# A change to a kernel

A Trainium2 kernel in raw Bass for eight cores. Each change is traced through the code before it is run; then its result is given, and at the end why.

## The inputs

From the reference program:

~~~python
D_MODEL = 2048
BATCH = 1
SEQ = 512
DEPTH = 2
N_A_LAYERS = DEPTH // 2
N_B_LAYERS = DEPTH - N_A_LAYERS
EPS = 1e-6
ROPE_THETA = 500000.0
Q_BLOCK = 128
NEG = -1e30
MLA_HEADS = 16
MLA_Q_LORA = 512
MLA_KV_LORA = 512
MLA_NOPE = 128
MLA_ROPE = 64
MLA_QK = MLA_NOPE + MLA_ROPE
MLA_V = 128
MLA_WIDTH = MLA_HEADS * MLA_V
MLA_IN = MLA_Q_LORA + MLA_KV_LORA + MLA_ROPE + MLA_WIDTH
SWA_HEADS = 32
SWA_KV_HEADS = 8
SWA_GROUP = SWA_HEADS // SWA_KV_HEADS
SWA_HEAD_DIM = 64
SWA_ROPE = SWA_HEAD_DIM // 4
SWA_WINDOW = 128
SWA_WIDTH = SWA_HEADS * SWA_HEAD_DIM
SWA_KV_WIDTH = SWA_KV_HEADS * SWA_HEAD_DIM
SWA_IN = 2 * SWA_WIDTH
kernel_name = 'yoco_mla_swa_sink_hybrid'
_drawn_inputs = setup_inputs
def setup_inputs(seed: int = 0) -> dict:
    key = jax.random.key(seed)
    ks = jax.random.split(key, 24)
    f32 = jnp.float32
    def w(k, shape, fan_in):
        return jax.random.normal(k, shape, f32) * (fan_in ** -0.5)
    def gain(k, shape):
        return 1.0 + 0.02 * jax.random.normal(k, shape, f32)
    nA, nB = N_A_LAYERS, N_B_LAYERS
    x = jax.random.normal(ks[0], (BATCH, SEQ, D_MODEL), f32)
    offsets = jax.random.randint(ks[1], (BATCH, 1), 0, 4096, dtype=jnp.int32)
    positions = offsets + jnp.arange(SEQ, dtype=jnp.int32)[None, :]
    return {
        'x': x,
        'positions': positions,
        'a_norm': gain(ks[2], (nA, D_MODEL)),
        'a_w_in': w(ks[3], (nA, D_MODEL, MLA_IN), D_MODEL),
        'a_q_latent_norm': gain(ks[4], (nA, MLA_Q_LORA)),
        'a_w_q_up': w(ks[5], (nA, MLA_Q_LORA, MLA_HEADS * MLA_QK), MLA_Q_LORA),
        'a_kv_latent_norm': gain(ks[6], (nA, MLA_KV_LORA)),
        'a_w_kv_up': w(ks[7], (nA, MLA_KV_LORA, MLA_HEADS * (MLA_NOPE + MLA_V)), MLA_KV_LORA),
        'a_q_head_norm': gain(ks[8], (nA, MLA_QK)),
        'a_k_head_norm': gain(ks[9], (nA, MLA_QK)),
        'a_w_o': w(ks[10], (nA, MLA_WIDTH, D_MODEL), MLA_WIDTH),
        'kv_norm': gain(ks[11], (D_MODEL,)),
        'kv_w': w(ks[12], (D_MODEL, 2 * SWA_KV_WIDTH), D_MODEL),
        'kv_k_head_norm': gain(ks[13], (SWA_HEAD_DIM,)),
        'b_norm': gain(ks[14], (nB, D_MODEL)),
        'b_w_in': w(ks[15], (nB, D_MODEL, SWA_IN), D_MODEL),
        'b_q_head_norm': gain(ks[16], (nB, SWA_HEAD_DIM)),
        'b_sinks': 0.5 * jax.random.normal(ks[17], (nB, SWA_HEADS), f32),
        'b_w_o': w(ks[18], (nB, SWA_WIDTH, D_MODEL), SWA_WIDTH),
    }
def setup_inputs(seed=0):
    import zlib
    import numpy as np
    out = dict(_drawn_inputs(seed))
    spreads = {}
    factors = {'a_norm': 8.0,
     'a_q_latent_norm': 8.0,
     'a_kv_latent_norm': 8.0,
     'a_q_head_norm': 8.0,
     'a_k_head_norm': 8.0,
     'kv_norm': 8.0,
     'kv_k_head_norm': 8.0,
     'b_norm': 8.0,
     'b_q_head_norm': 8.0,
     'b_sinks': 196.972}
    for name, (base, spread) in spreads.items():
        noise = np.random.default_rng([zlib.crc32(name.encode()), seed]).standard_normal(out[name].shape)
        drawn = base * np.exp(spread * noise) if base else spread * noise
        out[name] = __import__('jax').numpy.asarray(drawn.astype(out[name].dtype))
    for name, factor in factors.items():
        out[name] = (out[name] * factor).astype(out[name].dtype)
    return out
~~~

## The kernel

This version passes the check below. Parts that the changes do not touch are left out, as marked.

~~~python
from contextlib import ExitStack
import concourse.bass as bass
from concourse import mybir
import numpy as np
ALU = mybir.AluOpType
ACT = mybir.ActivationFunctionType
F32 = mybir.dt.float32
F32R = mybir.dt.float32r
BF16 = mybir.dt.bfloat16
I32 = mybir.dt.int32
AX_X = mybir.AxisListType.X
N_CORES = 8
P = 128
S = 512
D = 2048
KD = D // P
OWN = S // N_CORES
BAND = 128
WIN = OWN + BAND
HT = WIN // 2
# ... lines 21 to 25 left out
A_HEADS = 16
LORA = 512
KL = LORA // P
NOPE = 128
# ... lines 30 to 35 left out
A_GRP = 4
GROUPS_A = A_HEADS // A_GRP
TT = S // P
# ... lines 39 to 44 left out
PAIRS_B = B_HEADS // 2
QW = B_HEADS * HD
KW = B_KV * HD
NB = D // S
KVW_UNITS = 16
POOL_EVERY = 4
UW = 1024
G_RING = 3
Q_RING = 4
RING_A = 6
LAST_A = 2 * RING_A
RING_B = 10
RING = RING_B + LAST_A
AHEAD = 3
ARENA = 207 * 1024
C_IDENT, C_PERM, C_ONES, C_COS, C_SIN, C_STACK, C_INV, C_HEAD, C_PAIR, C_END = (
    0, 128, 256, 384, 512, 640, 704, 706, 850, 994)
G_A, G_KV, G_B, G_QA, G_KVA, G_QN, G_KN, G_QR, G_KR, G_SINK, G_BK, G_BQ, G_END = (
    0, 16, 32, 48, 52, 56, 57, 58, 59, 60, 76, 140, 204)
TAB = S + WIN
TAB_PARTS = 4
FREQS = ROPE // 2
# ... lines 67 to 73 stand in the diff
def head_of(i):
    return i - i // 3 - 1
def queries_after(j):
    u = j - 3 - (j > 9)
# ... lines 78 to 80 left out
def two_pi_parts():
    parts, rest = [], TWO_PI
    for _ in range(3):
        q = 2.0 ** (np.floor(np.log2(rest)) - 7)
        parts.append(float(np.floor(rest / q) * q))
        rest -= parts[-1]
    return parts + [float(np.float32(rest))]
class Plan:
    def __init__(self):
# ... lines 90 to 103 stand in the diff
            if queries_after(j):
                add("qup", 1)
        for g in range(GROUPS_A):
            add("kup", 2)
# ... lines 108 to 114 stand in the diff
            count += 1
            self.used.append(count)
        count = len(self.src)
        self.slot = [r % RING_A for r in range(count)]
        self.before = [r - RING_A if r >= RING_A else None for r in range(count)]
        self.loads = [16 * (r // RING_A + 1) for r in range(count)]
        self.plain, self.place = [], {}
        for i in range(KVW_UNITS):
            self.plain += [("kvw", i), ("bin", i)]
        self.plain += [("bin", i) for i in range(KVW_UNITS, 16 * NB)]
        self.plain += [("wob", i) for i in range(8 * NB)]
        for u, source in enumerate(self.plain):
# ... lines 127 to 138 stand in the diff
    plan = Plan()
    with ExitStack() as ctx:
        base = (nc.sbuf_base + 31) // 32 * 32
        ctx.enter_context(nc.sbuf_tensor("arena", [P, ARENA // 4], F32))
        def place(offset, *buffers):
            made = []
            for name, shape, dt in buffers:
                width = int(np.prod(shape[1:])) * (2 if dt == BF16 else 4)
                made.append(nc.alloc_sbuf_tensor_at(name, shape, dt, offset=base + offset))
                offset += (width + 31) // 32 * 32
            assert offset <= ARENA - 64, (buffers[-1][0], offset)
            return *made, offset
        (cst, ident_bf, mask_a, mask_b, gains, qgain, nsink, rq, qsum, mx, nmx, minus_half, mean_q, mean_k, ss_w, ss_k, factor,
         kr_mean, k_ss, k_mean, rk, den, rden, r1, cos_k, nsin_k,
         ssk, rkb, ssq, rqb, nmxb, denb, eskb, rdenb, high_a, raw_a, at_x) = place(
# ... lines 154 to 157 left out
            ("mean_q", [P, 2], F32), ("mean_k", [P, TT], F32), ("ss_w", [P, 2, 2], F32), ("ss_k", [P, TT, 2], F32), ("factor", [P, 4, TT], F32), ("kr_mean", [P, TT], F32),
# ... lines 159 to 162 left out
            ("high_a", [P, RING_A, UW], F32R), ("raw_a", [P, RING_A, UW], F32))
        low_a, _ = place(at_x - 4 * RING_A * UW, ("low_a", [P, RING_A, UW], F32R))
        ident, perm, ones = (cst[:, c:c + P] for c in (C_IDENT, C_PERM, C_ONES))
        stack = cst[:, C_STACK:C_INV]
        xk_hi, xk_lo, at_x1 = place(at_x, ("xk_hi", [P, KD, S], F32R), ("xk_lo", [P, KD, S], F32R))
        xk_raw, _ = place(at_x + 4 * KD * S, ("xk_raw", [P, KD, S], F32))
        qn, at_b, = place(at_x, ("qn", [P, A_HEADS, 2 * WIN], F32R))
        c_hi, c_lo, qr, v_tok, prob_t, end = place(
            at_b, ("c_hi", [P, KL, S], F32R), ("c_lo", [P, KL, S], F32R), ("qr", [P, A_HEADS, WIN], F32R),
            ("v_tok", [P, S // P, A_GRP * VD], F32), ("prob_t", [P, 4 * WIN], F32))
        assert end <= at_x1
        at_v = end - 4 * 4 * WIN - 4 * 4 * S
        raw_b, end = place(at_b, ("raw_b", [P, RING_B, UW], F32))
        assert end <= at_x1
        raw_c, _ = place(at_x - 8 * RING_A * UW, ("raw_c", [P, LAST_A, UW], F32))
        xq, at_t = place(at_x1, ("xq", [P, 2, KD, WIN], F32R))
        xq_raw, _ = place(at_x1 + 4 * KD * WIN, ("xq_raw", [P, KD, WIN], F32))
        kr_raw, kr0, krg, kr_t1, end = place(
            at_v, *((n, [P, S], F32) for n in ("kr_raw", "kr0", "krg", "kr_t1")))
        assert end <= at_x1
        k_hi, k_lo, k_tok, prob, end = place(
            at_x1, ("k_hi", [P, 2, S], F32R), ("k_lo", [P, 2, S], F32R), ("k_tok", [P, TT, A_GRP * NOPE], F32),
            ("prob", [P, 2, 2, S], F32))
        assert end <= at_t
        xkv, end = place(at_x1, ("xkv", [P, KD, WIN], F32))
        gate, cq_raw, at_th, = place(at_t, ("gate", [P, KD, WIN], F32), ("cq_raw", [P, KL, WIN], F32))
        sq_c, ckv, end = place(at_t, ("sq_c", [P, 2, S], F32), ("ckv", [P, KL, S], F32))
        assert end <= at_t + 4 * KD * WIN
        cq_sq, _ = place(at_th, ("cq_sq", [P, KL, WIN], F32))
# ... lines 192 to 201 stand in the diff
            ("rot", [P, 2, WIN], F32))
        k_sq, kr_h, kr_l, end = place(
            at_s + 4 * S, ("k_sq", [P, S], F32), ("kr_h", [P, 2, S], F32R), ("kr_l", [P, 2, S], F32R))
        pos_i, pos_f, angle, turn, red, fix, sines, cosines, end2 = place(
# ... lines 206 to 211 stand in the diff
            ("acc_own", [P, 2 * OWN], F32), ("kb_h", [P, B_KV, WIN], F32R), ("kb_l", [P, B_KV, WIN], F32R),
            ("kv_half", [P, KW], F32))
        v_b, kt, kt_sq, k_dup, kp, end = place(
            at_x, ("v_b", [P, 2, KW], F32), ("kt", [P, 2, KW], F32), ("kt_sq", [P, 2, KW], F32),
            ("k_dup", [P, 2, B_KV, 2, HD], F32), ("kp", [P, 4 * B_HEADS * BH], F32))
        assert end <= at_b
        pt_b, end = place(at_x + 4 * 2 * KW, ("pt_b", [P, PAIRS_B, 2, P], F32))
        assert end <= at_b
        qt, tmp_q, q_sq_b, q_st, end = place(
            at_t, ("qt", [P, QW], F32), ("tmp_q", [P, 2, S], F32), ("q_sq_b", [P, S], F32),
            ("q_st", [P, PAIRS_B, 2, OWN], F32R))
        assert end <= at_t + 2 * 4 * KD * WIN
        og_b, _ = place(at_t, ("og_b", [P, KD, OWN], F32))
        y, _ = place(at_t + 4 * (QW + 2 * S + S), ("y", [P, NB, S], F32))
        p_b, g_tmp, th_b, h_b, end = place(
            at_x1, ("p_b", [P, PAIRS_B, WIN], F32), ("g_tmp", [P, G_RING, S], F32), ("th_b", [P, S], F32),
            ("h_b", [P, S], F32))
        assert end <= at_t
        bank = [ctx.enter_context(nc.psum_tensor(f"bank{n}", [P, S], F32)) for n in range(8)]
        def sem(name):
            return ctx.enter_context(nc.semaphore(name))
        ld = [sem(f"ld{n}") for n in range(RING_A)]
        ld_b = [sem(f"ld_b{n}") for n in range(RING)]
        s_used_b = sem("s_used_b")
        s_pos, s_cst, s_gains, s_masks, s_store = (sem(n) for n in (
            "s_pos", "s_cst", "s_gains", "s_masks", "s_store"))
# ... lines 238 to 244 stand in the diff
            "s_sum", "s_mean", "s_pow", "s_diag", "s_spread", "s_rq"))
        s_cqsq, s_cqn, s_cqh, s_cql = (sem(n) for n in ("s_cqsq", "s_cqn", "s_cqh", "s_cql"))
        s_sqc, s_cn, s_ch, s_cl = (sem(n) for n in ("s_sqc", "s_cn", "s_ch", "s_cl"))
        s_gm, s_th, s_gate = sem("s_gm"), sem("s_th"), sem("s_gate")
        s_red, s_sin, s_spr, s_tab, s_tabt, s_tabs = (sem(n) for n in (
            "s_red", "s_sin", "s_spr", "s_tab", "s_tabt", "s_tabs"))
        s_krg, s_krp, s_krrot, s_krt, s_krtok, s_krsq, s_krsum = (sem(n) for n in (
            "s_krg", "s_krp", "s_krrot", "s_krt", "s_krtok", "s_krsq", "s_krsum"))
        s_qsq, s_qg, s_qp, s_rot, s_qrh, s_qrl, s_qh, s_ql, s_qs, s_qsc, s_rqt, s_rqm, s_rqn = (sem(n) for n in (
            "s_qsq", "s_qg", "s_qp", "s_rot", "s_qrh", "s_qrl", "s_qh", "s_ql", "s_qs", "s_qsc", "s_rqt", "s_rqm", "s_rqn"))
        s_k, s_kc, s_kss, s_kmean, s_rk, s_ksc, s_ktr, s_kh, s_kd = (sem(n) for n in (
            "s_k", "s_kc", "s_kss", "s_kmean", "s_rk", "s_ksc", "s_ktr", "s_kh", "s_kd"))
        s_sc, s_max, s_exp, s_rden, s_pn = (sem(n) for n in ("s_sc", "s_max", "s_exp", "s_rden", "s_pn"))
        s_pt, s_pt_a, s_pt_d, s_pv, s_of, s_ogh, s_ogl = (sem(n) for n in (
            "s_pt", "s_pt_a", "s_pt_d", "s_pv", "s_of", "s_ogh", "s_ogl"))
        s_v, s_va, s_vd = sem("s_v"), sem("s_va"), sem("s_vd")
        s_x1sq, s_x1h, s_acc1, s_accd, s_x1t, s_x1tok, s_sum1, s_mean1, s_r1 = (sem(n) for n in (
            "s_x1sq", "s_x1h", "s_acc1", "s_accd", "s_x1t", "s_x1tok", "s_sum1", "s_mean1", "s_r1"))
        s_kvh, s_kt, s_vb, s_ktsq, s_ssk, s_rkb, s_kro, s_kdup, s_kbt, s_kbh, s_kbl = (sem(n) for n in (
            "s_kvh", "s_kt", "s_vb", "s_ktsq", "s_ssk", "s_rkb", "s_kro", "s_kdup", "s_kbt", "s_kbh", "s_kbl"))
        s_qsb, s_ssq, s_rqb, s_qro, s_qt, s_qsth, s_qstl = (sem(n) for n in ("s_qsb", "s_ssq", "s_rqb", "s_qro", "s_qt", "s_qsth", "s_qstl"))
        s_sb, s_nmxb, s_expb, s_pb, s_ptb, s_ptb_e, s_pvb = (sem(n) for n in (
            "s_sb", "s_nmxb", "s_expb", "s_pb", "s_ptb", "s_ptb_e", "s_pvb"))
        s_gt, s_thb, s_ogb, s_y = (sem(n) for n in ("s_gt", "s_thb", "s_ogb", "s_y"))
        block = ctx.enter_context(nc.Block())
        N_CKV, N_KR, N_CQ = 0, KL, KL + 1
        N_PH = N_CQ + KL
        gates_at, queries_at = [], []
        for j in range(KD):
            gates_at.append(N_PH + len(gates_at) + len(queries_at))
            for i in queries_after(j):
                queries_at.append(N_PH + len(gates_at) + len(queries_at))
# ... lines 277 to 279 left out
        def low_part(r):
            return (s_lo_pool if plan.pool_low[r] else s_lo), plan.low[r]
# ... lines 282 to 293 left out
        def raw(r, n):
            return raw_a[:, plan.slot[r], 0:n]
        def high(r):
            return high_a[:, plan.slot[r], :]
        def low(r):
# ... lines 299 to 301 left out
        def plain(u):
# ... lines 303 to 305 left out
            slot = plan.slot[last_a(n - RING_B)]
# ... lines 307 to 309 left out
        def unit(name, i):
            return plan.start[name][i]
        def used(r):
            return plan.used[plan.w_of[r]]
        def out_count(n):
            if n <= N_KR:
                return used(unit("ckv", 2 * (n - N_CKV) + 1))
            if n < N_PH:
                return used(unit("cq", 2 * (n - N_CQ) + 1))
            if n in gates_at:
                return used(unit("gate", 2 * gates_at.index(n) + 1))
            if n in queries_at:
                i = queries_at.index(n)
                r = unit("qup", i // 2)
                return plan.half[plan.w_of[r]] if i % 2 == 0 else used(r)
            if n < N_BIN:
                return used(unit("wo", 2 * (n - N_WO) + 1))
# ... lines 327 to 331 left out
        def tile_ready(engine, name, signal, g, t):
            if t < TT - 1:
                engine.wait_ge(signal, (TT - 1) * g + t + 1)
            else:
                engine.wait_ge(s_used, used(unit(name, 2 * g + 1)))
        def split_end(name, i):
            return min(unit(name, i) + 1 + AHEAD, len(plan.src))
        def end_cq(j):
            return split_end("cq", 2 * j + 1)
        def end_gate(j):
            return split_end("gate", 2 * j + 1)
        def end_ckv(j):
            return split_end("ckv", 2 * j + 1)
        def end_qup(i):
            return split_end("qup", i // 2)
        def end_head(h):
            return unit("kup", 0) + 6 + h
# ... lines 349 to 351 left out
        def _(sp):
            sp.dma_start(gains[:, :], io["gains"]).then_inc(s_gains, 16)
            def residual(m):
                sp.wait_ge(s_of, 4 * m + 4)
                sp.dma_start(x_res[:, 4 * m:4 * m + 4, :], io["x_res"][:, 4 * m:4 * m + 4, :]).then_inc(s_res[m], 16)
            def load_plain(u):
                if u >= RING:
                    sp.wait_ge(s_used_b, u - RING + 1)
                elif u >= RING_B:
                    sp.wait_ge(s_used, used(last_a(u - RING_B)))
                elif u == 0:
                    sp.wait_ge(s_used, used(unit("vup", 2 * GROUPS_A - 1)))
                elif u == 4:
                    sp.wait_ge(s_sc, 2 * A_HEADS)
                elif u == 7:
# ... lines 367 to 391 stand in the diff
                    for u in range(4):
                        load_plain(u)
                if name == "wo" and RING_A <= i < 2 * RING_A:
# ... lines 395 to 397 left out
            for u in range(RING_B, len(plan.plain)):
                load_plain(u)
            for g in range(NB):
                sp.wait_ge(s_y, g + 1)
                sp.dma_start(io["out"][:, g * S:(g + 1) * S], y[0:OWN, g, :]).then_inc(s_store, 16)
            sp.wait_ge(s_store, 16 * NB)
        @block.gpsimd
        def _(pool):
            chain = [0]
            def link(ins):
                chain[0] += 1
                ins.then_inc(s_chain_p, 1)
                pool.wait_ge(s_chain_p, chain[0])
            link(nc.gpsimd.memset(minus_half[:, :], -0.5))
            def inverse_root(dst, src, n):
                return nc.gpsimd.tensor_tensor(dst, src, minus_half[0:src.shape[0], 0:n], ALU.pow)
            def factors(n, rows, tiles):
                pool.wait_ge(s_mean, n + 1)
                inverse_root(factor[0:rows, n, 0:tiles], factor[0:rows, n, 0:tiles], tiles).then_inc(s_pow, 1)
            def whole_turns(quarter):
                link(nc.gpsimd.tensor_scalar(turn[:, :], angle[:, :], 1.0 / TWO_PI, quarter, ALU.mult, ALU.add))
                link(nc.gpsimd.tensor_scalar(turn[:, :], turn[:, :], MAGIC, MAGIC, ALU.add, ALU.subtract))
                src = angle
                for piece in two_pi_parts():
                    link(nc.gpsimd.tensor_scalar(fix[:, :], turn[:, :], -piece, 1.0, ALU.mult, ALU.mult))
                    link(nc.gpsimd.tensor_tensor(red[:, :], fix[:, :], src[:, :], ALU.add))
                    src = red
# ... lines 425 to 442 left out
            factors(F_X, HT, 2)
            factors(F_Q, HT, 2)
            done = [0]
            def splits(end):
                while done[0] < end:
                    r = done[0]
                    if plan.pool_low[r]:
                        pool.wait_ge(s_hi, r + 1)
                        nc.gpsimd.tensor_tensor(low(r), raw(r, UW), high(r).bitcast(F32),
                                                ALU.subtract).then_inc(s_lo_pool, 1)
                    done[0] += 1
# ... lines 454 to 457 left out
            def scaled_keys(h):
# ... lines 459 to 464 left out
                at = h % A_GRP * NOPE
                by = rk[:, g % 2, :, h % A_GRP].unsqueeze(2).to_broadcast([P, TT, P])
                nc.gpsimd.tensor_tensor(k_tok[:, :, at:at + NOPE], k_tok[:, :, at:at + NOPE], by, ALU.mult)
                nc.gpsimd.tensor_tensor(kr_s[:, h % 2, :, :], kr_tok[:, :, :], by, ALU.mult).then_inc(s_ksc, 1)
            pool.wait_ge(s_rqm, 1)
            v = rq[0:HT, :, :].rearrange("p t h -> p (t h)")
# ... lines 471 to 474 left out
            for h in range(A_HEADS):
                if h + 2 < A_HEADS:
                    scaled_keys(h + 2)
                for t in range(2):
                    pool.wait_ge(s_rden, 2 * h + t + 1)
                    v = prob[0:HT, h % 2, t, :]
                    c = 2 * (h % 2) + t
                    nc.gpsimd.tensor_scalar(v, v, rden[0:HT, c:c + 1], 1.0, ALU.mult, ALU.mult).then_inc(s_pn, 1)
            for j in range(KD):
                splits(end_wo(j))
# ... lines 485 to 503 left out
        def _(act):
            def copy(dst, src, scale=None):
                if scale is None:
                    return nc.scalar.activation(dst, src, ACT.Copy)
                return nc.scalar.activation(dst, src, ACT.Copy, scale=scale)
            def square(dst, src):
                return nc.scalar.activation(dst, src, ACT.Square)
            done = [0]
# ... lines 512 to 528 stand in the diff
                out_ready(n)
                if n >= 3:
                    act.wait_ge(s_pd, n - 2)
                copy(tmp[:, n % 3, :], out_bank(n)[:, WIN:2 * WIN]).then_inc(s_pa, 1)
            act.wait_ge(s_gains, 16)
            copy(qgain[:, 1:2], gains[:, G_QR:G_QR + 1], A_SCALE)
            def key_input_high(n):
                act.wait_ge(ld_b[n], 16)
# ... lines 537 to 539 left out
            def query_input_high(n):
                act.wait_ge(ld_b[XK_UNITS + n], 16)
# ... lines 542 to 544 left out
            for i in range(2):
                splits(i + 1)
                for n in range(XK_UNITS // 2 * i, XK_UNITS // 2 * (i + 1)):
                    key_input_high(n)
            for j in range(KL):
                splits(end_ckv(j))
                out_ready(N_CKV + j)
# ... lines 552 to 561 stand in the diff
                    copy(mask_a[:, :, :], masks_f[:, 0:2 * S].rearrange("p (t s) -> p t s", t=2))
                    copy(mask_b[:, :], masks_f[:, 2 * S:2 * S + WIN])
            splits(end_ckv(KL))
            out_ready(N_KR)
            copy(kr_raw[:, :], bank[N_KR % 2][:, :]).then_inc(s_pa, 1)
            def table_sines():
                for n, v in enumerate((sines, cosines)):
                    act.wait_ge(s_red, n + 1)
                    nc.scalar.activation(v[:, :], v[:, :], ACT.Sin).then_inc(s_sin, 1)
            def tables_out():
                act.wait_ge(s_spr, 2 * TAB_PARTS)
                for q in range(TAB_PARTS):
                    copy(sin_t[:, q * TW:(q + 1) * TW], bank[4 + q][:, 0:TW])
                    copy(cos_t[:, q * TW:(q + 1) * TW], bank[4 + q][:, TW:2 * TW]).then_inc(s_tab, 1)
# ... lines 576 to 580 left out
            def latents_high(j):
                act.wait_ge(s_cn, j + 1)
                copy(c_hi[:, j, :], ckv[:, j, :]).then_inc(s_ch, 1)
# ... lines 584 to 587 left out
            def queries_gained(i):
                act.wait_ge(s_pd, queries_at[i] + 1)
                p, h = pair_of(i), head_of(i)
                if p is not None:
# ... lines 592 to 599 left out
            def latent_query_squares(j):
                act.wait_ge(s_pd, N_CQ + j + 1)
                square(cq_sq[:, j, :], cq_raw[:, j, :]).then_inc(s_cqsq, 1)
# ... lines 603 to 608 stand in the diff
                else:
                    latent_query_squares(j - 1)
                if j == 1:
                    table_sines()
                if j == 3:
                    latent_query_squares(j)
                    for k in range(KL):
# ... lines 616 to 618 left out
            for j in range(KD):
                splits(end_gate(j))
                second_half(gates_at[j])
                if j == 2:
                    act.wait_ge(s_cqn, 1)
                    copy(cq[:, :, 0:WIN], cq_raw[:, :, :]).then_inc(s_cqh, 1)
                if j == 9:
                    gate_tanh(0)
                for i in queries_after(j):
                    splits(end_qup(i))
# ... lines 629 to 656 left out
            splits(end_head(-1) - 1)
            act.wait_ge(s_cl, KL)
# ... lines 659 to 664 left out
            def probs(h):
                for t in range(2):
# ... lines 667 to 670 left out
                    nc.scalar.activation(prob[0:HT, h % 2, t, :], bank[2 + t][0:HT, :], ACT.Exp,
                                         bias=nmx[0:HT, c:c + 1], scale=rq[0:HT, t, h:h + 1],
                                         accum_out=den[0:HT, c:c + 1]).then_inc(s_exp, 1)
# ... lines 674 to 678 left out
            def gated_high(h):
                act.wait_ge(s_of, h + 1)
                copy(qn[:, h, 0:WIN], of[:, h % 2, :]).then_inc(s_ogh, 1)
# ... lines 682 to 758 left out
            def stack_high(b):
                act.wait_ge(s_qt, b + 1)
                src = bank[4 + 2 * b][:, :].rearrange("p (h s) -> p h s", s=OWN)
                copy(q_st[0:HD, 8 * b:8 * b + 8, 0, :], src[0:HD])
                copy(q_st[HD:P, 8 * b:8 * b + 8, 1, :], src[HD:P]).then_inc(s_qsth, 1)
# ... lines 764 to 827 left out
        def _(dve):
            chain = [0]
            def link(ins):
                chain[0] += 1
                ins.then_inc(s_chain_d, 1)
                dve.wait_ge(s_chain_d, chain[0])
            def rest(dst, src, high, scale=None):
                if scale is None:
                    return nc.vector.tensor_tensor(dst, src, high.bitcast(F32), ALU.subtract)
                return nc.vector.scalar_tensor_tensor(out=dst, in0=src, scalar=scale, in1=high.bitcast(F32),
                                                      op0=ALU.mult, op1=ALU.subtract)
            def spread(n, rows, tiles):
# ... lines 840 to 842 left out
                for t in range(tiles):
                    ins = nc.vector.tensor_scalar(diag[0:rows, t, 0:rows], ident[0:rows, 0:rows],
                                                  factor[0:rows, n, t:t + 1], None, ALU.mult)
                ins.then_inc(s_diag, 1)
# ... lines 847 to 853 stand in the diff
            def splits(end):
                while done[0] < end:
                    split(done[0])
                    done[0] += 1
            def join(n, dst):
                dve.wait_ge(s_pa, pa_count(n))
                return nc.vector.tensor_tensor(dst, out_bank(n)[:, 0:WIN], tmp[:, n % 3, :], ALU.add)
            def pa_count(n):
                if n < N_WO:
                    return n + 1 - KL
                return n + 1 - KL - KD
# ... lines 865 to 876 left out
            def query_input_low(n):
                dve.wait_ge(s_xh, XK_UNITS + n + 1)
                for k in range(XQ_CH * n, XQ_CH * n + XQ_CH):
                    ins = rest(xq[:, 1, k, :], xq_raw[:, k, :], xq[:, 0, k, :], gains[:, G_A + k:G_A + k + 1])
                ins.then_inc(s_xl, 1)
            for i in range(2):
                splits(i + 1)
# ... lines 884 to 890 stand in the diff
                link(nc.vector.tensor_scalar(mean_q[0:HT, :], mean_q[0:HT, :], EPS, None, ALU.mult))
            def query_mean():
                dve.wait_ge(s_sum, KL + 1)
# ... lines 894 to 900 stand in the diff
                link(nc.vector.tensor_scalar(mean_k[:, :], mean_k[:, :], EPS, None, ALU.mult))
            def queries_scaled():
                dve.wait_ge(s_spread, F_Q + 1)
                for k in range(KL):
# ... lines 905 to 908 left out
            def latents_out(j):
                dve.wait_ge(s_sqc, j + 1)
                nc.vector.tensor_copy(ckv[:, j, :], bank[(N_CKV + j) % 2][:, :]).then_inc(s_pd, 1)
            def latents_mean():
                dve.wait_ge(s_sum, KL)
                nc.vector.scalar_tensor_tensor(out=factor[:, F_C, :], in0=bank[5][:, 0:TT], scalar=1.0 / LORA,
# ... lines 915 to 924 stand in the diff
            splits(end_ckv(3))
            spread(F_K, P, TT)
            latents_out(3)
            splits(end_ckv(KL))
# ... lines 929 to 932 left out
            def latents_normalized(j):
                if j == 0:
                    dve.wait_ge(s_spread, F_C + 1)
                nc.vector.scalar_tensor_tensor(out=ckv[:, j, :], in0=ckv[:, j, :],
                                               scalar=gains[:, G_KVA + j:G_KVA + j + 1], in1=bank[2][:, :],
                                               op0=ALU.mult, op1=ALU.mult).then_inc(s_cn, 1)
            def rotary_keys():
                dve.wait_ge(s_krg, 1)
                dve.wait_ge(s_tab, TAB_PARTS)
                nc.vector.tensor_tensor(kr_t1[:, :], krg[:, :], cos_t[:, 0:S], ALU.mult)
                dve.wait_ge(s_krp, 1)
                link(nc.vector.tensor_tensor(kr_raw[:, :], bank[7][:, :], sin_t[:, 0:S], ALU.mult))
# ... lines 945 to 949 left out
            def rotate(p):
# ... lines 951 to 955 left out
                nc.vector.tensor_tensor(rt1[:, :], q_g[:, p % Q_RING, :], cos_t[:, S:TAB], ALU.mult)
                dve.wait_ge(s_qp, p + 1)
                link(nc.vector.tensor_tensor(rt2[:, :], bank[4 + p % 2][:, 0:WIN], sin_t[:, S:TAB], ALU.mult))
# ... lines 959 to 964 left out
            def queries_joined(i):
                if i >= Q_RING:
                    dve.wait_ge(s_qsq, i + 1 - Q_RING)
                    if pair_of(i - Q_RING) is not None:
# ... lines 969 to 972 left out
            def gate_scaled(b):
                dve.wait_ge(s_pd, gates_at[8 * b + 7] + 1)
                v = gate[:, 8 * b:8 * b + 8, :]
                nc.vector.tensor_tensor(v, v, r_q[:, :].unsqueeze(1).to_broadcast([P, 8, WIN]),
# ... lines 977 to 982 left out
            def latents_low(k):
                dve.wait_ge(s_ch, k + 1)
                rest(c_lo[:, k, :], ckv[:, k, :], c_hi[:, k, :]).then_inc(s_cl, 1)
# ... lines 986 to 997 left out
            for j in range(KD):
# ... lines 999 to 1003 left out
                if j == 5:
                    dve.wait_ge(s_cl, KL)
# ... lines 1006 to 1011 left out
                if j == 1:
                    dve.wait_ge(s_spread, F_X + 1)
                    nc.vector.tensor_copy(r_q[:, :], bank[2][:, 0:WIN]).then_inc(s_rq, 1)
                if j == 2:
                    dve.wait_ge(s_cqh, 1)
                    rest(cq[:, :, WIN:2 * WIN], cq_raw[:, :, :], cq[:, :, 0:WIN]).then_inc(s_cql, 1)
# ... lines 1018 to 1076 left out
            def reciprocals(h):
                for t in range(2):
                    c = 2 * (h % 2) + t
                    dve.wait_ge(s_exp, 2 * h + t + 1)
                    nc.vector.reciprocal(rden[0:HT, c:c + 1], den[0:HT, c:c + 1]).then_inc(s_rden, 1)
# ... lines 1082 to 1093 left out
            def gated_low(h):
                dve.wait_ge(s_ogh, h + 1)
                rest(qn[:, h, WIN:2 * WIN], of[:, h % 2, :], qn[:, h, 0:WIN]).then_inc(s_ogl, 1)
# ... lines 1097 to 1120 left out
            for j in range(KD):
# ... lines 1122 to 1125 left out
                dve.wait_ge(s_used, out_count(n))
# ... lines 1127 to 1205 left out
            def stack_low(b):
                dve.wait_ge(s_qsth, b + 1)
                src = bank[4 + 2 * b][:, :].rearrange("p (h s) -> p h s", s=OWN)
                heads = slice(8 * b, 8 * b + 8)
                rest(q_st[HD:P, heads, 0, :], src[0:HD], q_st[0:HD, heads, 0, :])
                rest(q_st[0:HD, heads, 1, :], src[HD:P], q_st[HD:P, heads, 1, :]).then_inc(s_qstl, 1)
# ... lines 1212 to 1283 left out
            for g in range(NB):
# ... lines 1285 to 1288 left out
                dve.wait_ge(s_pa, n + 1 - KL - KD)
# ... lines 1290 to 1293 left out
        def _(pe):
# ... lines 1295 to 1297 left out
            def bank_free(n):
# ... lines 1299 to 1311 left out
                elif n >= 2:
                    if n - 2 >= N_BIN + NB:
                        pe.wait_ge(s_pa, n - 1 - KL - KD)
                    if not N_BIN + NB <= n - 2 < N_WOB:
                        pe.wait_ge(s_pd, pd_count(n - 2))
            def window_chunk(n, tiles, acts, before=lambda k: None):
                dst = out_bank(n)
                bank_free(n)
                for k, (r, at) in enumerate(tiles):
# ... lines 1321 to 1337 left out
                    if last or tiles[k + 1][0] != r:
                        ins.then_inc(s_used, 1)
# ... lines 1340 to 1357 left out
            def spread_tables():
                pe.wait_ge(s_sin, 2)
                for n, (v, at) in enumerate(((sines, C_SIN), (cosines, C_COS))):
                    for q in range(TAB_PARTS):
                        rows = slice(q * FREQS, (q + 1) * FREQS)
# ... lines 1363 to 1374 left out
            for j in range(KL + 1):
                n = N_CKV + j
                bank_free(n)
                for k in range(KD):
# ... lines 1379 to 1386 left out
                    if k % 8 == 7:
                        mm.then_inc(s_used, 1)
# ... lines 1389 to 1393 left out
            pe.wait_ge(s_xl, XK_UNITS + XQ_UNITS)
# ... lines 1395 to 1402 left out
            def query_sums(i):
                pe.wait_ge(s_qsq, i + 1)
                if pair_of(i) is not None:
                    at = C_PAIR + A_HEADS - 2 * pair_of(i)
                else:
                    at = C_HEAD + A_HEADS - head_of(i)
# ... lines 1409 to 1439 left out
            for j in range(KD):
                window_chunk(gates_at[j], rows_of("gate", j), inputs)
                if j == 0:
                    pe.wait_ge(s_cqsq, KL)
                    token_sums(bank[3], [cq_sq[:, c, :] for c in range(KL)], HT)
                    pe.wait_ge(s_cn, KL)
# ... lines 1446 to 1454 left out
            def tokens_group(name, signal, g, free, dst):
                rs = [unit(name, 2 * g + i) for i in range(2)]
                slots = [weights(r) for r in rs]
                for t in range(TT):
                    free(t)
                    for k in range(KL):
# ... lines 1461 to 1463 left out
                        if t == TT - 1 and k % 2:
                            mm.then_inc(s_used, 1)
# ... lines 1466 to 1491 left out
            def key_transposes(h):
# ... lines 1493 to 1497 left out
                at = h % A_GRP * NOPE
# ... lines 1499 to 1515 left out
            def transposed_probs(h):
                pe.wait_ge(s_pn, 2 * h + 2)
                for b in range(2):
                    if h:
                        pe.wait_ge(s_pt_d if b else s_pt_a, h)
                    for k in range(2):
                        for t in range(2):
                            at = k * WIN + t * HT
# ... lines 1524 to 1539 left out
            pe.wait_ge(s_cl, KL)
# ... lines 1541 to 1570 left out
            for table, dst in ((cos_t, bank[6]), (sin_t, bank[7])):
                for t, at in enumerate((0, WIN - P)):
                    mm = nc.tensor.transpose(dst[:, t * P:(t + 1) * P], table[:, S + at:S + at + P], ident)
# ... lines 1574 to 1587 left out
            def stream_sums():
                pe.wait_ge(s_accd, 1)
                pe.wait_ge(s_tabs, 1)
                nc.tensor.matmul(bank[6][:, 0:1], acc_1[:, 0:BAND], ones[:, 0:1], start=True, stop=True)
                nc.tensor.matmul(bank[6][:, 1:2], acc_own[:, :], ones[:, 0:1], start=True,
# ... lines 1593 to 1599 stand in the diff
                w = landed("kvw", i)
                if i == 8:
                    pe.wait_ge(s_x1tok, KD // 4)
                halo, own = bank[2 + 2 * (i // 8)], bank[3 + 2 * (i // 8)]
# ... lines 1604 to 1638 left out
            def transposed_b(m):
# ... lines 1640 to 1647 left out
                for a in range(2):
                    for c in range(2):
                        at = a * 2 * P + c * P
                        mm = nc.tensor.transpose(probs_bank(m)[:, at:at + P],
# ... lines 1652 to 1663 left out
            def gate_columns(g):
                pe.wait_ge(s_pa, N_BIN + NB + g + 1 - KL - KD)
                pe.wait_ge(s_ptb_e, 7 + g // 2)
                for f in range(4):
                    at = (4 * g + f) % 8 * OWN
# ... lines 1669 to 1671 left out
            def keys_transposed(b):
# ... lines 1673 to 1677 left out
                for g in range(2):
                    for t in range(2):
                        at, n = g * WIN + t * BAND, OWN if t else BAND
# ... lines 1681 to 1784 left out
def build(nc):
    io = {n: nc.dram_tensor(f"in_{n}", s, I32 if n == "pos" else F32, kind="ExternalInput").ap()
          for n, s in _SHAPES.items()}
    io["out"] = nc.dram_tensor("out", (OWN, D), F32, kind="ExternalOutput").ap()
    trunk(nc, io)
def kernel(x, positions, a_norm, a_w_in, a_q_latent_norm, a_w_q_up, a_kv_latent_norm, a_w_kv_up,
# ... lines 1791 to 1804 left out
    def rows(v):
# ... lines 1806 to 1836 left out
~~~

## The check

Each version is built for the chip and then run in the instruction-level simulator with its race detector on. The run must end, and the outputs must be finite and agree with the reference within bounds. A version can fail by a data race, a semaphore race, a deadlock, NaN or inf, wrong values, a read of memory that it has not written, or a refusal by the build. The simulator fills memory that was never written with NaN and refuses most reads of bytes that still belong to an earlier tile.

## Change 1, to the kernel above

~~~diff
--- before.py
+++ after.py
@@ -67,7 +67,9 @@
 TW = TAB // TAB_PARTS
 XQ_UNITS, XQ_CH = 4, 4
 XK_UNITS, XK_CH = 8, 2
-INPUTS = ("xw", "xs")
+SQ_RING = 3
+SQUARES = [("xs", i) for i in range(2 * TT)] + [("xw", i) for i in range(4)]
+SQUARES_AFTER = {3: 3, 5: 1, 6: 1, 7: 1, 8: 1, 9: 1, 10: 1, 11: 1, 12: 1, 13: 1}
 F_K, F_C, F_X, F_Q = 0, 1, 2, 3
 def pair_of(i):
     return i // 3 if i % 3 == 0 else None
@@ -90,14 +92,7 @@
         self.src, self.start = [], {}
         self.w_of, self.used, self.half = [], [], {}
         add = self.add
-        add("ckv", 3)
-        for i in range(TT):
-            add("xs", 2)
-            add("ckv", 1)
-        for i in range(2):
-            add("xw", 2)
-            add("ckv", 1)
-        add("ckv", 1)
+        add("ckv", 2 * KL + 2)
         add("cq", 2 * KL)
         for j in range(KD):
             add("gate", 2)
@@ -108,7 +103,7 @@
             add("vup", 2)
         add("wo", 2 * KD)
         count = 0
-        for w, (name, _) in enumerate(s for s in self.src if s[0] not in INPUTS):
+        for w, (name, _) in enumerate(self.src):
             if name == "qup":
                 count += 1
                 self.half[w] = count
@@ -127,12 +122,11 @@
             self.place[source] = u
         self.pool_low = [r >= self.start["wo"][0] + 2 * POOL_EVERY and r % POOL_EVERY == 0
                          for r in range(len(self.src))]
-        self.low = [sum(self.pool_low[r] == self.pool_low[q] and self.src[q][0] not in ("xw", "xs")
-                        for q in range(r + 1)) for r in range(len(self.src))]
+        self.low = [sum(self.pool_low[r] == self.pool_low[q] for q in range(r + 1)) for r in range(len(self.src))]
     def add(self, name, count):
         index = self.start.setdefault(name, [])
         for _ in range(count):
-            self.w_of.append(None if name in INPUTS else sum(w is not None for w in self.w_of))
+            self.w_of.append(len(self.w_of))
             index.append(len(self.src))
             self.src.append((name, len(index) - 1))
 def trunk(nc, io):
@@ -192,10 +186,11 @@
         th, end = place(at_th, ("th", [P, KD // 2, WIN], F32))
         kr_s, end2 = place(at_th, ("kr_s", [P, 2, TT, P], F32))
         assert end2 <= end
-        (tmp, r_q, diag, cos_t, sin_t, cq, of, at_s) = place(
+        (tmp, r_q, diag, cos_t, sin_t, at_cq) = place(
             end + 12 * S, ("tmp", [P, 3, WIN], F32), ("r_q", [P, WIN], F32),
             ("diag", [P, TT, P], F32), ("cos_t", [P, TAB], F32),
-            ("sin_t", [P, TAB], F32), ("cq", [P, KL, 2 * WIN], F32R), ("of", [P, 2, WIN], F32))
+            ("sin_t", [P, TAB], F32))
+        cq, of, at_s = place(at_cq, ("cq", [P, KL, 2 * WIN], F32R), ("of", [P, 2, WIN], F32))
         kr_tok, kr_sq, q_raw, q_sq, q_g, rt1, rt2, rot, end = place(
             at_s, ("kr_tok", [P, TT, P], F32), ("kr_sq", [P, S], F32), ("q_raw", [P, Q_RING, WIN], F32),
             ("q_sq", [P, Q_RING, WIN], F32), ("q_g", [P, Q_RING, WIN], F32), ("rt1", [P, WIN], F32), ("rt2", [P, WIN], F32),
@@ -206,6 +201,8 @@
             at_s, ("pos_i", [P, TW], I32), *((n, [P, TW], F32) for n in (
                 "pos_f", "angle", "turn", "red", "fix", "sines", "cosines")))
         masks_f, end2 = place(end2, ("masks_f", [P, 2 * S + WIN], F32))
+        sq_raw = [place(at, (f"sq_raw{n}", [P, UW], F32))[0]
+                  for n, at in enumerate((at_th + 4 * KL * WIN, at_th + 4 * KL * WIN + 4 * UW, at_cq))]
         x_res, x1, x1_tok, xb, x1_sq, acc_1, acc_own, kb_h, kb_l, kv_half, end = place(
             at_t, ("x_res", [P, KD, WIN], F32), ("x1", [P, KD, WIN], F32), ("x1_tok", [P, D], F32),
             ("xb", [P, KD, OWN], F32), ("x1_sq", [P, 2, WIN], F32), ("acc_1", [P, WIN], F32),
@@ -238,7 +235,7 @@
         s_res = [sem(f"s_res{n}") for n in range(4)]
         s_hi, s_lo, s_lo_pool, s_used = sem("s_hi"), sem("s_lo"), sem("s_lo_pool"), sem("s_used")
         s_pa, s_pd = sem("s_pa"), sem("s_pd")
-        s_chain_d, s_chain_p, s_chain_a = sem("s_chain_d"), sem("s_chain_p"), sem("s_chain_a")
+        s_chain_d, s_chain_p, s_xsq = sem("s_chain_d"), sem("s_chain_p"), sem("s_xsq")
         s_gain = sem("s_gain")
         s_xh, s_xl = sem("s_xh"), sem("s_xl")
         s_sum, s_mean, s_pow, s_diag, s_spread, s_rq = (sem(n) for n in (
@@ -367,25 +364,33 @@
                     sp.wait_ge(s_pv, A_HEADS)
                 name, i = plan.plain[u]
                 sp.dma_start(plain(u), io[name][i]).then_inc(ld_b[u % RING], 16)
+            squares = [0]
+            def load_squares():
+                q = squares[0]
+                squares[0] += 1
+                name, i = SQUARES[q]
+                if q >= SQ_RING:
+                    sp.wait_ge(s_xsq, q - SQ_RING + 1)
+                sp.dma_start(sq_raw[q % SQ_RING][0:HT if name == "xw" else P, :], io[name][i]
+                             ).then_inc(ld_b[XK_UNITS + XQ_UNITS + q % SQ_RING], 16)
             for r, (name, i) in enumerate(plan.src):
                 before = plan.before[r]
                 if before is not None:
-                    kind, n = plan.src[before]
-                    if kind in INPUTS:
-                        sp.wait_ge(s_hi, before + 1)
-                    else:
-                        sp.wait_ge(s_used, used(before))
-                sp.dma_start(raw(r, UW)[0:HT if name == "xw" else P, :], io[name][i]).then_inc(ld[plan.slot[r]], 16)
+                    sp.wait_ge(s_used, used(before))
+                sp.dma_start(raw(r, UW), io[name][i]).then_inc(ld[plan.slot[r]], 16)
                 if name == "ckv" and i < 2:
                     for n in range(XK_UNITS // 2 * i, XK_UNITS // 2 * (i + 1)):
                         sp.dma_start(xk_raw[:, XK_CH * n:XK_CH * n + XK_CH, :], io["xk"][n]).then_inc(ld_b[n], 16)
-                if (name, i) == ("ckv", 3):
+                if (name, i) == ("ckv", 2):
                     sp.dma_start(cst[:, :], io["consts"]).then_inc(s_cst, 16)
                     sp.dma_start(pos_i[:, :], io["pos"]).then_inc(s_pos, 16)
                     sp.dma_start(masks_f[:, :], io["masks"]).then_inc(s_masks, 16)
+                if (name, i) == ("ckv", 4):
                     for n in range(XQ_UNITS):
                         sp.dma_start(xq_raw[:, XQ_CH * n:XQ_CH * n + XQ_CH, :], io["xq"][n]
                                      ).then_inc(ld_b[XK_UNITS + n], 16)
+                for _ in range(SQUARES_AFTER.get(r, 0)):
+                    load_squares()
                 if (name, i) == ("wo", RING_A - 1):
                     for m in range(3):
                         residual(m)
@@ -512,17 +517,22 @@
             def split(r):
                 name, i = plan.src[r]
                 act.wait_ge(ld[plan.slot[r]], plan.loads[r])
-                if name in ("xw", "xs"):
-                    rows, sums = (HT, ss_w) if name == "xw" else (P, ss_k)
-                    v = raw(r, UW)[0:rows, :]
-                    nc.scalar.activation(v, v, ACT.Square,
-                                         accum_out=sums[0:rows, i // 2, i % 2:i % 2 + 1]).then_inc(s_hi, 1)
-                else:
-                    copy(high(r), raw(r, UW)).then_inc(s_hi, 1)
+                copy(high(r), raw(r, UW)).then_inc(s_hi, 1)
             def splits(end):
                 while done[0] < end:
                     split(done[0])
                     done[0] += 1
+            squared = [0]
+            def input_squares(end):
+                while squared[0] < end:
+                    q = squared[0]
+                    squared[0] += 1
+                    act.wait_ge(ld_b[XK_UNITS + XQ_UNITS + q % SQ_RING], 16 * (q // SQ_RING + 1))
+                    name, i = SQUARES[q]
+                    rows, sums = (HT, ss_w) if name == "xw" else (P, ss_k)
+                    v = sq_raw[q % SQ_RING][0:rows, :]
+                    nc.scalar.activation(v, v, ACT.Square,
+                                         accum_out=sums[0:rows, i // 2, i % 2:i % 2 + 1]).then_inc(s_xsq, 1)
             def out_ready(n):
                 act.wait_ge(s_used, out_count(n))
             def second_half(n):
@@ -552,10 +562,11 @@
                 if j >= 2:
                     act.wait_ge(s_sum, j - 1)
                 square(sq_c[:, j % 2, :], bank[(N_CKV + j) % 2][:, :]).then_inc(s_sqc, 1)
-                if j == 0:
+                input_squares((3, 5, 8, 8)[j])
+                if j == 1:
                     for n in range(XQ_UNITS):
                         query_input_high(n)
-                if j == 1:
+                if j == 0:
                     act.wait_ge(s_cst, 16)
                     act.wait_ge(s_masks, 16)
                     copy(ident_bf[:, :], ident)
@@ -603,6 +614,7 @@
             for j in range(KL):
                 splits(end_cq(j))
                 second_half(N_CQ + j)
+                input_squares((10, 12, 12, 12)[j])
                 if j == 0:
                     act.wait_ge(s_pd, N_KR + 1)
                     copy(krg[:, :], kr0[:, :], gains[:, G_KR:G_KR + 1]).then_inc(s_krg, 1)
@@ -847,7 +859,7 @@
             done = [0]
             def split(r):
                 name, i = plan.src[r]
-                if plan.pool_low[r] or name in INPUTS:
+                if plan.pool_low[r]:
                     return
                 dve.wait_ge(s_hi, r + 1)
                 rest(low(r), raw(r, UW), high(r)).then_inc(s_lo, 1)
@@ -884,7 +896,7 @@
                 for n in range(XK_UNITS // 2 * i, XK_UNITS // 2 * (i + 1)):
                     key_input_low(n)
             def input_mean():
-                dve.wait_ge(s_hi, unit("xw", 3) + 1)
+                dve.wait_ge(s_xsq, len(SQUARES))
                 link(nc.vector.tensor_tensor(mean_q[0:HT, :], ss_w[0:HT, :, 0], ss_w[0:HT, :, 1], ALU.add))
                 link(nc.vector.tensor_scalar(mean_q[0:HT, :], mean_q[0:HT, :], 1.0 / D, EPS, ALU.mult, ALU.add))
                 nc.vector.tensor_copy(factor[0:HT, F_X, 0:2], mean_q[0:HT, :]).then_inc(s_mean, 1)
@@ -894,7 +906,7 @@
                 nc.vector.scalar_tensor_tensor(out=factor[0:HT, F_Q, 0:2], in0=bank[3][0:HT, 0:2], scalar=1.0 / LORA,
                                                in1=mean_q[0:HT, :], op0=ALU.mult, op1=ALU.add).then_inc(s_mean, 1)
             def key_mean():
-                dve.wait_ge(s_hi, unit("xs", 2 * TT - 1) + 1)
+                dve.wait_ge(s_xsq, 2 * TT)
                 link(nc.vector.tensor_tensor(mean_k[:, :], ss_k[:, :, 0], ss_k[:, :, 1], ALU.add))
                 link(nc.vector.tensor_scalar(mean_k[:, :], mean_k[:, :], 1.0 / D, EPS, ALU.mult, ALU.add))
                 nc.vector.tensor_copy(factor[:, F_K, :], mean_k[:, :]).then_inc(s_mean, 1)
@@ -915,10 +927,10 @@
                                                in1=mean_k[:, :], op0=ALU.mult, op1=ALU.add).then_inc(s_mean, 1)
             splits(end_ckv(0))
             latents_out(0)
+            splits(end_ckv(1))
+            latents_out(1)
             for n in range(XQ_UNITS):
                 query_input_low(n)
-            splits(end_ckv(1))
-            latents_out(1)
             splits(end_ckv(2))
             latents_out(2)
             key_mean()
@@ -1593,7 +1605,8 @@
                                  stop=True).then_inc(s_sum1, 1)
             def landed(name, i):
                 u = plan.place[name, i]
-                first = u % RING < XK_UNITS + XQ_UNITS
+                n = u % RING - XK_UNITS - XQ_UNITS
+                first = 1 if n < 0 else len(SQUARES) // SQ_RING if n < SQ_RING else 0
                 pe.wait_ge(ld_b[u % RING], 16 * (u // RING + 1 + first))
                 return plain(u)
             def kv_unit(i):
~~~

### Trace

1. The hunks in order.
 - Constants: `INPUTS` goes; `SQ_RING = 3`, `SQUARES` (8 "xs", 4 "xw") and `SQUARES_AFTER` arrive.
 - `Plan`: `add("ckv", 2 * KL + 2)` replaces the interleaved xs/xw units; the filters in `w`, `low` and `w_of` go.
 - Placement: `cq`, `of` are placed from `at_cq`; `sq_raw[0..2]` are new.
 - Semaphores: `s_chain_a` becomes `s_xsq`.
 - SP: `load_squares` is added on `ld_b[12..14]`; the ring wait always uses `s_used`; consts move to ckv 2 and xq to ckv 4.
 - ACT: `split` only copies; `input_squares` is new and is called in the ckv and cq loops; the xq and mask work swap trips.
 - DVE: `split` loses its filter; the means wait on `s_xsq`; `query_input_low` moves after `latents_out(1)`.
 - PE: `landed` counts earlier uses of `ld_b`.

2. Unit numbers. `KL = LORA // P` is 4, so ckv is r = 0..9 and cq is r = 10..17. `used` and `w_of` now agree one to one. Every r gives one `s_hi`, so `dve.wait_ge(s_hi, r + 1)` counts correctly. For every r below the wo units `pool_low` is false, so `low[r]` = r + 1, matching one `s_lo` per split.

3. Placement. Is `sq_raw` over live bytes? `xq` spans `at_x1` to `at_t`, 2·4·16·192 = 24576 bytes. `gate` is 12288 and `cq_raw` 3072, so `at_th` = `at_t` + 15360. `cq_sq` takes 3072 bytes there. `sq_raw0` is `at_th` + 3072..7168 and `sq_raw1` is 7168..11264. `th` ends at 6144, and `tmp` starts 6144 later at 12288, so both fit below `tmp`. `th` and `kr_s` overlap `sq_raw0` but are written only in the gate phase or later. `sq_c` and `ckv` end by `at_t` + 12288. `sq_raw2` is 4096 bytes inside `cq` (4·384·4 = 6144), and `cq` is first written at gate j = 2 by ACT, behind its wait for `s_cqn`. `sq_raw` reaches neither the masks nor the table scratch, which start at `at_s`. No overlap in time appears.

4. Semaphore reuse in `landed`. Each of `ld_b[12..14]` receives 12 / 3 = 4 square loads, and `first` is `len(SQUARES) // SQ_RING` = 4 for n = 0..2. For n < 0 it is 1, and for n ≥ 3 it is 0. For u = 12 the wait is 16·(0 + 1 + 4) = 80, which matches. Within the squares, the load of q waits for `s_xsq` ≥ q − 2, so the earlier load into the same slot has been consumed and only one load is in flight per semaphore. This closes.

5. SP schedule of squares. `SQUARES_AFTER` gives q0..q2 at r = 3, then q3 at r = 5, q4 at 6, q5 at 7, q6 at 8, q7 at 9, q8 at 10, q9 at 11, q10 at 12, q11 at 13. The line `sp.wait_ge(s_xsq, q - SQ_RING + 1)` makes these waits: q3→1, q4→2, q5→3, q6→4, q7→5, q8→6, q9→7, q10→8, q11→9. The SP program holds each of them before the raw load of the next r.

6. Does ACT supply those values in time in the ckv loop? `end_ckv(j)` = (2j + 1) + 1 + 3 = 2j + 5.
 - j = 0: `splits(5)` needs r ≤ 4, which SP issues freely. Then `input_squares(3)` gives `s_xsq` = 3. Consts were issued at r = 2, so the wait on `s_cst` closes.
 - j = 1: `splits(7)` needs r = 5, 6. Before r = 6 SP needs `s_xsq` ≥ 1 and `used(0)`, both available. `input_squares(5)` needs q3 and q4, issued at r = 5, 6: waits 1 and 2. `s_xsq` = 5. xq was issued at r = 4.
 - j = 2: `splits(9)` needs r = 7, 8; before r = 8, q5 waits 3. `input_squares(8)` needs q7, behind r = 9 with `used(3)` and waits 4 and 5. `s_xsq` = 8.
 - j = 3: `splits(11)` needs r = 10, behind q7. `input_squares(8)` adds nothing.
 - After the loop, `splits(end_ckv(KL))` = unit 9 + 4 = 13 needs r = 11, 12. In front of r = 12 stand q8 (6) and q9 (7), both met.

7. DVE order in the same phase. `latents_out(1)` waits `s_sqc` ≥ 2, signalled before ACT does `query_input_high` at j = 1; then `query_input_low` waits `s_xh`. The reordered DVE code matches ACT. `key_mean` waits `s_xsq` ≥ 8, reached at ACT's j = 2 without DVE's later work. It closes.

8. The cq loop, first trip. ACT runs `splits(end_cq(j))`, then `second_half(N_CQ + j)`, then `input_squares((10, 12, 12, 12)[j])`. `end_cq(0)` = `split_end("cq", 1)` = 11 + 1 + `AHEAD` = 15. So `splits(15)` must finish r = 13 and r = 14 while `s_xsq` is still 8. For r = 14 ACT executes `act.wait_ge(ld[2], 48)`, since slot = 14 % 6 = 2 and loads = 16·(2 + 1).
 Is r = 14 issued by then? SP at r = 12 does q10 with wait 8: met. At r = 13 it waits `used(7)`, issues raw 13, then calls `load_squares` for q = 11, whose wait is `s_xsq` ≥ 9. Raw 14 comes only in the next trip of that same SP loop.

9. Who could make `s_xsq` reach 9? Its only increment is in `input_squares`, a function the diff introduces, and its only two calls are those in the ckv and cq loops. The unchanged left-out lines cannot call a name that did not exist. The ninth square (q = 8, loaded after r = 10) is called only after `splits(15)`. Thus SP waits for `s_xsq` 9, ACT waits for the load of r = 14, and each is in front of what the other needs. `ld[2]` has only r = 2 and r = 8 before r = 14, so it holds 32, not 48. No other increment fills it: squares and plain loads use `ld_b`.

10. Recheck of the q11 number: 3 at r = 3, plus one each at r = 5..12 (8 of them) makes 11 loaded, so r = 13 carries index 11. 11 − 3 + 1 = 9. The ACT total before cq is `(3, 5, 8, 8)[3]` = 8. The gap of one stands. With 8 squares done, q10 passes and q11 does not.

11. Remaining places: `input_mean` waits for `s_xsq` 12, which is correct in count but never reached. The Square activations read and write fp32 SBUF with an accumulator output, as the previous form did, and are legal. Whether a left-out line still uses `s_chain_a` is not visible.

12. Weighing: placement, ring counts and semaphore reuse hold. The cycle of step 9 does not depend on timing, since both queues issue their waits in program order and no other producer exists. The forecast is a hang at ACT's first cq trip, with SP held at r = 13.

Verdict before the run: it deadlocks (chance of passing: 3 in 100).

### Result

The version deadlocked.

~~~text
DeadlockException: Deadlock detected!
simulate(): machine quiescent with 26 timeline(s) still parked — deadlock:
  Core 0: ACT waits for SP, SP waits for ACT.
  Core 0: ACT is stuck at I-1048 (Activation, kernel.py:512): ld2 (Sem102) is 32 and must be >= 48. SP I-234 (DMACopy, kernel.py:380) would add 16, but comes 1 instruction after I-232, where SP is stuck; 15 more instructions would add to it.
  Core 0: SP is stuck at I-232 (DMACopy, 
~~~

## Trying a fix

Step 9 found it. ACT's I-1048 wants `ld2` at 48, the load of r = 14; SP's cut line is likely square 11's wait for `s_xsq` 9, with ACT stopped at 8. ACT must take square 8 before `splits(15)`; taking all twelve also frees `input_mean`.

~~~diff
--- before.py
+++ after.py
@@ -563,5 +563,5 @@
                     act.wait_ge(s_sum, j - 1)
                 square(sq_c[:, j % 2, :], bank[(N_CKV + j) % 2][:, :]).then_inc(s_sqc, 1)
-                input_squares((3, 5, 8, 8)[j])
+                input_squares((3, 5, 8, 12)[j])
                 if j == 1:
                     for n in range(XQ_UNITS):
~~~

At j = 3 ACT has seen `used(7)`, so SP can issue raw loads up to r = 13. Squares 8 to 11 wait for `s_xsq` 6 to 9, which ACT supplies in order; raw 14 follows. The later `input_squares` calls add nothing. Staging and counts stay the same. The remaining risk is a second fault in left-out lines, such as an overlap in `sq_raw` or a wait in the gate phase that the hang hid. Chance of passing: 83 in 100.

The patched version passed the check.

The pass confirms that the wait cycle of step 9 is gone; the patched version was not run on a chip. The patch cures it. Squares 8 to 11 now run in trip 3, and the cq call does nothing. "ACT must take square 8 before `splits(15)`" holds only for the printed load order: by the counts, square 11 behind unit 14 would also do, which no run tested. The cq calls would take squares up to 12 in any case once the cycle is broken; whether `input_mean` needs all twelve in trip 3 turns on its left-out call, and the pass does not show it. The message's line for SP is cut, but it says that SP waits for ACT, which fits the wait for `s_xsq`.

## Why change 1 failed

Each engine meets its waits in program order, and `input_squares` alone raises `s_xsq`; both come from the code. So a load queued behind another ring's wait needs that ring's consumer to move first. Before the change the squares were units of the same ring: SP loaded them and `splits` took them in one order, with one `s_hi` each, so ACT could not ask for a unit that stood behind a square it had yet to take.

A chip would hang too, since the cycle lies in the kernel's own semaphores; the Trainium skill's page "Debugging Trainium Hangs" lists unsatisfiable semaphore waits as a cause.

The trace in hindsight. The forecast was right, and steps 8 and 9 decided it. Step 10's recount of q = 11 also holds. Step 11 leaves open whether a left-out line uses `s_chain_a`; the simulator reached a deadlock, so the build did not refuse it. Step 3 compares lifetimes partly through left-out lines for `th` and `kr_s`; the patched version keeps that placement and passes the check.

To carry over. When loads of a second ring are woven into one in-order load queue, list for each such load the consumer count it waits for, and check that the consumer reaches it before needing any load issued behind it.
